# A change to a kernel

A Trainium2 kernel in raw Bass. Each change is traced through the code before it is run; then its result is given, and at the end why.

## The inputs

From the reference program:

~~~python
D_MODEL = 1024
BATCH = 1
SEQ = 256
DEPTH = 2
EPS = 1e-6
SB_HEADS = 8
SB_HEAD_DIM = D_MODEL // 16
SB_WIDTH = SB_HEADS * SB_HEAD_DIM
SB_BLOCK = 128
GLA_HEADS = 4
GLA_DV = D_MODEL // 8
GLA_DK = GLA_DV // 2
GLA_KW = GLA_HEADS * GLA_DK
GLA_VW = GLA_HEADS * GLA_DV
GLA_GATE_RANK = 16
GLA_GATE_NORM = 16.0
GLA_CHUNK = 64
AB_SPLITS = [SB_WIDTH, 2 * SB_WIDTH, 3 * SB_WIDTH,
             3 * SB_WIDTH + GLA_KW, 3 * SB_WIDTH + 2 * GLA_KW,
             3 * SB_WIDTH + 2 * GLA_KW + GLA_VW,
             3 * SB_WIDTH + 2 * GLA_KW + 2 * GLA_VW]
AB_IN = 3 * SB_WIDTH + 2 * GLA_KW + 2 * GLA_VW + GLA_GATE_RANK
AB_MIX = SB_WIDTH + GLA_VW
SGU_WIDTH = 2 * D_MODEL
SGU_GROUPS = 8
SGU_GROUP_DIM = SGU_WIDTH // SGU_GROUPS
SGU_CHUNK = 128
PEER_HEADS = 8
PEER_TOPK = 16
N_KEYS = 128
N_EXPERTS = N_KEYS * N_KEYS
PEER_QDIM = 256
PEER_QHALF = PEER_QDIM // 2
PEER_TOKEN_BLOCK = 128
kernel_name = "hybrid_sb_gla_sgu_peer"
_drawn_inputs = setup_inputs
def setup_inputs(seed: int = 0) -> dict:
    key = jax.random.key(seed)
    ks = jax.random.split(key, 20)
    n_even = (DEPTH + 1) // 2
    n_odd = DEPTH // 2
    nrm = jax.random.normal
    f32 = jnp.float32
    return {
        "x": nrm(ks[0], (BATCH, SEQ, D_MODEL), f32),
        "norm_mix": 1.0 + 0.02 * nrm(ks[1], (DEPTH, D_MODEL), f32),
        "norm_ffn": 1.0 + 0.02 * nrm(ks[2], (DEPTH, D_MODEL), f32),
        "ab_w_in": nrm(ks[3], (n_even, D_MODEL, AB_IN), f32) * D_MODEL ** -0.5,
        "ab_w_alpha2": nrm(ks[4], (n_even, GLA_GATE_RANK, GLA_KW), f32) * GLA_GATE_RANK ** -0.5,
        "ab_b_alpha2": 0.1 * nrm(ks[5], (n_even, GLA_KW), f32),
        "ab_gla_norm": 1.0 + 0.02 * nrm(ks[6], (n_even, GLA_VW), f32),
        "ab_w_out": nrm(ks[7], (n_even, AB_MIX, D_MODEL), f32) * AB_MIX ** -0.5,
        "c_w_in": nrm(ks[8], (n_odd, D_MODEL, 2 * SGU_WIDTH), f32) * D_MODEL ** -0.5,
        "c_v_norm": 1.0 + 0.02 * nrm(ks[9], (n_odd, SGU_WIDTH), f32),
        "c_w_spatial": nrm(ks[10], (n_odd, SGU_GROUPS, SGU_CHUNK, SGU_CHUNK), f32) * SGU_CHUNK ** -0.5,
        "c_b_spatial": 1.0 + 0.02 * nrm(ks[11], (n_odd, SGU_GROUPS, SGU_CHUNK), f32),
        "c_w_out": nrm(ks[12], (n_odd, SGU_WIDTH, D_MODEL), f32) * SGU_WIDTH ** -0.5,
        "peer_w_q": nrm(ks[13], (DEPTH, D_MODEL, PEER_HEADS * PEER_QDIM), f32) * D_MODEL ** -0.5,
        "peer_subkeys": nrm(ks[14], (DEPTH, PEER_HEADS, 2, N_KEYS, PEER_QHALF), f32) * PEER_QHALF ** -0.5,
        "peer_u": nrm(ks[15], (DEPTH, N_EXPERTS, D_MODEL), f32) * D_MODEL ** -0.5,
        "peer_v": nrm(ks[16], (DEPTH, N_EXPERTS, D_MODEL), f32) * PEER_HEADS ** -0.5,
        "final_norm": 1.0 + 0.02 * nrm(ks[17], (D_MODEL,), f32),
    }
def setup_inputs(seed=0):
    import zlib
    import numpy as np
    out = dict(_drawn_inputs(seed))
    spreads = {}
    factors = {}
    for name, (base, spread) in spreads.items():
        noise = np.random.default_rng([zlib.crc32(name.encode()), seed]).standard_normal(out[name].shape)
        drawn = base * np.exp(spread * noise) if base else spread * noise
        out[name] = __import__('jax').numpy.asarray(drawn.astype(out[name].dtype))
    for name, factor in factors.items():
        out[name] = (out[name] * factor).astype(out[name].dtype)
    return out
~~~

## The kernel

This version passes the check below. Parts that the changes do not touch are left out, as marked.

~~~python
import concourse.bass as bass
from concourse import mybir
from collections import namedtuple
from contextlib import ExitStack
P = 128
NBLK = 2
T = P * NBLK
D = 1024
KT = D // P
CH = 512
EPS = 1e-6
SBH, SBD = 8, 64
GH, GDK, GDV, GC = 4, 64, 128, 64
RANK = 16
GATE_NORM = 16.0
SGW, SGG, SGC = 2048, 8, 256
PH, TOPK, NK = 8, 16, 128
NE = PH * TOPK
NEG = -1.0e30
LOWEST = -3.0e38
SLOTS = 8
STEPS = NE
PARTS = 4
PHEADS = PH // PARTS
PQ = 2 * PHEADS
WB = 4
BATCHES = 6
N_CONSTS = 2
N_MASKS = 14
IDENT_MASKS = 2
MIX_COLS, GLA_COLS, ALPHA_COLS, BIAS_COLS = 0, 2 * KT, 2 * KT + GH, 2 * KT + GH + 2
GAIN_COLS = BIAS_COLS + SGG
VNORM_COLS = GAIN_COLS + 3 * KT
N_COLS = VNORM_COLS + SGW // P
LAST_COL = 11
VNORM_COL = 14
def banks_of(kind, args):
    return {"TRANSPOSE": lambda: 2 * len(args[0]), "PROJQK": lambda: 4, "PROJV": lambda: 1,
            "RANK": lambda: 1, "ALPHA": lambda: 1, "GQ": lambda: 1, "GK": lambda: 1, "GG": lambda: 1, "GV": lambda: 1,
            "KD": lambda: 2, "GS": lambda: NBLK, "KV": lambda: 2 if args[0] == 0 else 1, "SOUT": lambda: 1,
            "GLAREAD": lambda: 1, "GLAT": lambda: 1,
            "VEC": lambda: 2, "VVEC": lambda: 2,
            "QPROD": lambda: 1, "QDOT": lambda: 1,
            "ZPROJ": lambda: 1, "MIXG": lambda: 1, "MIXT": lambda: 1, "MIXO": lambda: 1,
            }.get(kind, lambda: 0)()
TAKES = {"HTAKE": "TRANSPOSE", "STAKE": "SOUT", "GLATAKE": "GLAT", "QTAKE": "QPROD", "DTAKE": "QDOT", "QMORE": "QPROD", "ZMORE": "ZPROJ", "OMORE": "MIXO",
         "ZTAKE": "ZPROJ", "GTAKE": "MIXG", "TTAKE": "MIXT", "OTAKE": "MIXO"}
PIECES_OF = {"QMORE": 4, "ZMORE": 2, "OMORE": 2}
def first_chunk_holds(layer, m):
    return layer == 0 and m == 0
def chunks_of(kind, args):
    if kind == "QPROD":
        layer, b, m, heads = args
        return int(layer == 1 or (b == 0 and not first_chunk_holds(layer, m)))
    if kind in ("GG", "GV"):
        return int(kind == "GG" and args[0] == 0)
    return {"PROJQK": 2, "GQ": 1, "WOUT": 2, "ZPROJ": 1, "MIXO": 2}.get(kind, 0)
def in_batch(i):
    if i < 2:
        return [(hd, 0, 0) for hd in range(4 * i, 4 * i + 4)]
    return [(hd, kb, 1) for hd in (2 * i - 4, 2 * i - 3) for kb in range(NBLK)]
STICK_BANK = (0, 1, 2, 3, 0, 1)
GAINS = ("ffn0", "ffn1", "final")
ALL = tuple(range(PHEADS))
TILES = 2 * PHEADS
Z_PIECES = 4
O_PIECES = 8
Z_ORDER = ((4, 5, 6, 7, 0, 1, 2, 3), (3, 2, 4, 5, 6, 7, 0, 1))
LOW_ROOMS = ((0, 1), (2, 3))
SCORES_ROOM, Z_HIGH_ROOM, Z_LOW_ROOM = 4, 5, 6
MORE_ROOMS = (7, 8)
N_ROOMS = 9
TK_PARTS = 6
def gather_with(layer, b, *schedules):
    behind = {}
    for step, stage in (entry for schedule in schedules for entry in schedule):
        behind.setdefault(step, []).append(stage)
    out, at = [("ACC", layer, b)], 0
    for step in range(STEPS):
        if step in behind or step + 1 == STEPS:
            out.append(("GATHER", layer, b, at, step + 1))
            out += behind.get(step, [])
            at = step + 1
    return out
def transposed(norm, *blocks):
    return [("TRANSPOSE", blocks, norm), ("HTAKE", blocks, norm)]
def scored(layer, b, m, heads):
    q = (layer, b, m, heads)
    return [("QPROD", *q)] + [("QMORE", *q, i) for i in range(1, 2 * len(heads))] + [("QTAKE", *q), ("QDOT", *q)]
def projected(at, layer, b, m, gap=2):
    q = (layer, b, m, ALL)
    steps = [int(at + gap * i) for i in range(TILES)]
    done = steps[-1] + 1
    return ([(steps[0], ("QPROD", *q))] + [(steps[i], ("QMORE", *q, i)) for i in range(1, TILES)]
            + [(done, ("QTAKE", *q)), (done + 1, ("QDOT", *q)), (done + 3, ("DTAKE", *q))])
def ranked_now(layer, b, hd):
    out = [("TOPK", layer, b, hd, part) for part in range(TK_PARTS)]
    return out[:4] + [("GEXP", layer, b, hd)] + out[4:]
def ranked(at, layer, b, hd, gap=1):
    out = [(at + gap * part, ("TOPK", layer, b, hd, part)) for part in range(TK_PARTS)]
    return out[:4] + [(at + gap * 4, ("GEXP", layer, b, hd))] + out[4:]
def normed(at, name, b):
    vec = [(at + 1, ("VEC", name, b))] if name in GAINS else []
    return [(at, ("NORM", name, (b,)))] + vec + [(at + 1, ("NMEAN", name, b)), (at + 2, ("NSCALE", name, b))]
def normed_now(name, *blocks):
    return [("NORM", name, blocks)] + [(part, name, b) for b in blocks for part in ("NMEAN", "NSCALE")]
def mixed(at, b, k):
    return [(at, ("MIXG", b, k)), (at + 2, ("GTAKE", b, k)), (at + 3, ("MIXT", b, k)), (at + 5, ("TTAKE", b, k))]
def trunk_for(b, gap, order, between={}):
    out = [(0, ("QKEYS", 1))] if b == 0 else []
    out += [(1, ("ADD", 0, b))] + normed(2, "mix1", b) + [(5, ("TRANSPOSE", (b,), "mix1")), (6, ("HTAKE", (b,), "mix1"))]
    at = 7
    for j in order:
        steps = [int(at + gap * q) for q in range(Z_PIECES)]
        out += [(steps[0], ("ZPROJ", b, j))] + [(steps[q], ("ZMORE", b, j, q)) for q in range(1, Z_PIECES)]
        end = steps[-1]
        at += gap * Z_PIECES
        out += [(end + 1, ("ZTAKE", b, j))]
        if j == 7:
            out += [(end + 2, ("VNORM", b)), (int(at), ("VVEC", b, 0)), (end + 4, ("VMEAN", b)), (end + 5, ("VSCALE", b, 0))]
        elif j < 4:
            if j == 0:
                out += [(int(at), ("VVEC", b, 1)), (int(at) + 1, ("VSCALE", b, 1))]
            if order[0] == 4:
                out += mixed(end, b, j)
            elif j == 0:
                for i, k in enumerate((2, 3, 0)):
                    out += mixed(int(at) + 2 + 2 * i, b, k)
            elif j == 1:
                out += mixed(end + 1, b, j)
        if j in between:
            out += projected(at, 1, *between[j], gap)
            at += gap * TILES
    for n in range(2):
        steps = [int(at + gap * q) for q in range(O_PIECES)]
        out += [(steps[0], ("MIXO", b, n))] + [(steps[q], ("OMORE", b, n, q)) for q in range(1, O_PIECES)]
        at += gap * O_PIECES
        out += [(steps[-1] + 2, ("OTAKE", b, n))]
    at = steps[-1] + 2
    out += normed(at + 1, "ffn1", b) + [(at + 4, ("TRANSPOSE", (b,), "ffn1")), (at + 5, ("HTAKE", (b,), "ffn1"))]
    return sorted(out + projected(at + 5, 1, b, 0, 1.5) + ranked(at + 14, 1, b, 0), key=lambda entry: entry[0])
def ranks_for(b):
    return (ranked(0, 1, b, 1) + projected(1, 1, b, 1, 1.5) + ranked(12, 1, b, 2, 2) + ranked(25, 1, b, 3, 2)
            + ranked(39, 1, b, 4, 2) + ranked(52, 1, b, 5, 2) + ranked(68, 1, b, 6, 2) + ranked(83, 1, b, 7, 2))
def parts_for(b):
    return ranks_for(b) + projected(25, 1, b, 2) + projected(53, 1, b, 3)
def parts_of_layer0():
    out = [(0, ("SOUT", 1)), (1, ("STAKE", 1)), (1, ("GLASTAT", 1)), (2, ("GLAMEAN", 1)), (3, ("GLAOUT", 1)),
           (4, ("GLAT", 1)), (5, ("GLATAKE", 1)), (6, ("SPATIAL",)), (20, ("CAUSAL",))]
    out += [(step, ("OUT", 1, n, q)) for n, steps in enumerate(((2, 3, 6, 7), (4, 5, 8, 9))) for q, step in enumerate(steps)]
    out += ranked(0, 0, 0, 1) + [(10, ("OADD", 1))] + normed(11, "ffn0", 1)
    out += [(15, ("TRANSPOSE", (1,), "ffn0")), (16, ("HTAKE", (1,), "ffn0"))]
    return (out + projected(12, 0, 0, 1, 1) + ranked(20, 0, 0, 2) + ranked(26, 0, 0, 3)
            + projected(27, 0, 0, 2) + ranked(38, 0, 0, 4, 2) + projected(38, 0, 1, 1, 5) + ranked(50, 0, 0, 5, 2)
            + projected(56, 0, 1, 2, 3) + projected(68, 0, 0, 3, 1.5) + ranked(77, 0, 0, 6) + projected(76, 0, 1, 0, 4)
            + ranked(85, 0, 0, 7, 2) + projected(91, 0, 1, 3, 4) + ranked(97, 0, 1, 0, 2) + ranked(108, 0, 1, 1, 2)
            + ranked(120, 0, 1, 2))
def rest_of_layer0():
    return (ranked(2, 0, 1, 3, 2) + ranked(14, 0, 1, 4, 2) + ranked(26, 0, 1, 5, 2) + ranked(37, 0, 1, 6, 2)
            + ranked(48, 0, 1, 7, 2))
PLAN = ([("COLS",)] + normed_now("mix0", 0) + normed_now("mix0", 1) + transposed("mix0", 0, 1)
        + [("PROJQK",), ("STICKZ", 0), ("STICKZ", 1), ("SOFT", 0), ("SOFTLN", 0), ("LOG", 0), ("SOFT", 1), ("SOFTLN", 1),
           ("LOG", 1), ("PROJV", 0), ("RANK",), ("STICKE", 0), ("ALPHA",), ("STICKE", 1), ("GQ",), ("GK",),
           ("GG", 0), ("KD",), ("GG", 1), ("GS",), ("GV", 0), ("QKEYS", 0), ("WOUT",), ("SOUT", 0), ("STAKE", 0), ("KV", 0),
           ("OUT", 0, 0, 0), ("OUT", 0, 0, 1), ("GLAREAD", 0), ("OUT", 0, 1, 0), ("OUT", 0, 1, 1),
           ("GLASTAT", 0), ("GLAMEAN", 0), ("GLAOUT", 0), ("GLAT", 0), ("GLATAKE", 0), ("OUT", 0, 0, 2), ("OUT", 0, 0, 3), ("OUT", 0, 1, 2), ("OUT", 0, 1, 3),
           ("VEC", "ffn0", 0), ("STICKZ", 2), ("STICKZ", 3), ("OADD", 0), *normed_now("ffn0", 0),
           ("TRANSPOSE", (0,), "ffn0"), ("HTAKE", (0,), "ffn0")]
        + scored(0, 0, 0, (0,)) + [("DTAKE", 0, 0, 0, (0,)), ("STICKZ", 4), ("STICKZ", 5), ("SOFT", 2, 3, 4, 5)]
        + ranked_now(0, 0, 0)
        + [("SOFTLN", 2, 3, 4, 5), ("GV", 1), ("PROJV", 1), ("LOG", 2, 3, 4, 5)] + scored(0, 0, 0, (1,))[:-1]
        + [("STICKE", 2), ("STICKE", 3), ("KV", 1), ("QDOT", 0, 0, 0, (1,)), ("DTAKE", 0, 0, 0, (1,)),
           ("STICKE", 4), ("STICKE", 5), ("GLAREAD", 1)]
        + gather_with(0, 0, parts_of_layer0())
        + gather_with(0, 1, trunk_for(0, 1.9, Z_ORDER[0]), rest_of_layer0())
        + gather_with(1, 0, ranks_for(0), trunk_for(1, 1.6, Z_ORDER[1], {4: (0, 2), 0: (0, 3)}))
        + gather_with(1, 1, [(1, ("ADD", 1, 0))], parts_for(1), normed(14, "final", 0) + [(16, ("STORE", 0))])
        + [("FINISH",)])
IDS_ORDER = {stage[1:]: k for k, stage in enumerate(s for s in PLAN if s[0] == "GEXP")}
Place = namedtuple("Place", "bank chunk x_writes banks")
def walk():
    bank = chunk = x_writes = 0
    banks, chunks = {}, {}
    for kind, *args in PLAN:
        first = (TAKES[kind], *args[:PIECES_OF.get(kind, len(args))]) if kind in TAKES else (kind, *args)
        banks[kind, *args] = banks[first] if kind in TAKES else bank
        if first == (kind, *args):
            shared = kind == "QPROD" and args[0] == 0 and args[1] == 1 and args[2] > 0
            chunks[first] = chunks["QPROD", 0, 0, *args[2:]] if shared else chunk
        yield kind, args, Place(banks[kind, *args], chunks.get(first, chunk), x_writes, banks)
        bank += banks_of(kind, args)
        chunk += chunks_of(kind, args)
        x_writes += kind in ("ADD", "OADD") or (kind == "OTAKE" and args[1] == 1)
def half_uses(kind, args, places):
    if kind == "ZPROJ":
        return (places["ZMORE", *args, 1], places["ZMORE", *args, 3])
    if kind == "MIXO":
        return tuple(places["OMORE", *args, q] for q in (1, 3, 5, 7))
    if kind == "QPROD":
        last = (0, 1, *args[2:]) if args[0] == 0 else args
        done = places["QMORE", *last, TILES - 1] if len(args[3]) == PHEADS else places["QTAKE", *args]
        return (done, done)
    return None
def weight_rooms():
    places = {stage: at for at, stage in enumerate(PLAN)}
    last_mix = [max(places["MIXT", b, k] for k in range(4)) for b in range(NBLK)]
    spans = {SCORES_ROOM: [(places["TOPK", 0, 1, PH - 1, TK_PARTS - 1], places["VEC", "final", 0])]}
# ... lines 208 to 217 left out
    for kind, args, at in walk():
        for i in range(chunks_of(kind, args)):
# ... lines 220 to 222 left out
            for half in range(2):
                if uses is None:
                    room, wait = 2 * (n % 2) + half, "used"
                    used_until[room] = places["OUT", 1, i, 3] if kind == "WOUT" else places[name]
                elif name in kept and half in kept_halves[kept[name]]:
                    room, wait = homes[kept[name]][half], None
# ... lines 229 to 235 left out
                    choice = []
                    for r in range(N_ROOMS):
                        free_from, ok = used_until[r], r < SCORES_ROOM
                        for a, z in spans.get(r, ()):
                            if a < begin and until < z:
                                free_from, ok = max(free_from, a), True
                        if ok and free_from < begin and r not in pinned:
                            choice.append((free_from, r))
                    forced = name == ("ZPROJ", 0, 2) and half == 0
                    free_from, room = max(choice, key=lambda c: c[1]) if forced else min(choice)
                    wait = "used" if used_until[room] == free_from else "span"
                    used_until[room] = end
                if wait:
                    fills[room] += 1
                place.append(room)
                number.append(fills[room])
                new.append(wait)
                if half in kept_halves.get(name, ()):
                    pinned.add(room)
            rooms.append(place)
            numbers.append(number)
            fresh.append(new)
            homes[name] = place
    return rooms, numbers, fresh
ROOMS, FILLS, LOADS = weight_rooms()
HALVES = {}
for _stage in PLAN:
    if (_stage[0] == "ZMORE" and _stage[3] == 1) or (_stage[0] == "OMORE" and _stage[3] in (1, 3, 5)):
        HALVES[_stage] = len(HALVES) + 1
BANKS = {}
QUERIES = {}
for _kind, _args, _at in walk():
    BANKS[_kind, *_args] = _at.bank
    if _kind == "QPROD":
        QUERIES[*_args,] = len(QUERIES) % 3
def trunk(nc, x_in, cols, ab_w_in, ab_w_rank, ab_w_alpha2, ab_w_out, c_w_in, c_spatial, c_w_out,
          peer_w_q, peer_keys, peer_uv, out):
    f32, i32, u32 = mybir.dt.float32, mybir.dt.int32, mybir.dt.uint32
    ALU = mybir.AluOpType
    ACT = mybir.ActivationFunctionType
    AX = mybir.AxisListType
    ctx = ExitStack()
    with ctx:
        def sb(name, shape, dt=f32):
            return ctx.enter_context(nc.sbuf_tensor(name, shape, dt))
        def sem(name):
            return ctx.enter_context(nc.semaphore(name))
        x = sb("x", [P, NBLK, D])
        h = sb("h", [P, NBLK, D])
        hT = sb("hT", [P, KT, T])
        mixT = sb("mixT", [P, KT, T])
        weights = sb("weights", [P, 2, KT, CH])
        more = sb("more", [P, 2, KT // 2, CH])
        ring = sb("ring", [P, SLOTS, 2 * D])
        z = sb("z", [P, 2 * SGW])
        scores = sb("scores", [P, 2 * PH * NK])
        scores1 = sb("scores1", [P, 2 * PH * NK])
        stick_masks = sb("stick_masks", [P, 4, P])
        last_decay = sb("last_decay", [P, 2])
        consts = sb("consts", [P, N_COLS])
        keysT = sb("keysT", [P, 2 * PH, NK])
        spatialT = sb("spatialT", [P, SGG, P])
        queries = sb("queries", [P, 3, CH])
        diag = sb("diag", [P, SLOTS, P])
        ident = sb("ident", [P, P])
        digits = sb("digits", [P, TOPK])
        w_alpha = sb("w_alpha", [RANK, GH * GDK])
# ... lines 303 to 321 left out
        acc = [ctx.enter_context(nc.psum_tensor(f"acc{k}", [P, CH], f32)) for k in range(4)]
        work = [ctx.enter_context(nc.psum_tensor(f"work{k}", [P, CH], f32)) for k in range(WB)]
        def slots(k, n=1):
            return ring[:, :, :].rearrange("p a b -> p (a b)")[:, k * D:(k + n) * D]
# ... lines 326 to 331 left out
        before = stick_masks[:, 2, :]
# ... lines 333 to 406 left out
        def await_bank(eng, n):
            eng.wait_ge(full[n % WB], n // WB + 1)
            return work[n % WB]
        def claim_bank(eng, n):
            if n >= WB:
                eng.wait_ge(free[n % WB], n // WB)
            return work[n % WB]
        def await_chunk(eng, n, halves=(0, 1)):
            for half in halves:
                eng.wait_ge(chunk_in[ROOMS[n][half]], 16 * FILLS[n][half])
            return [wide_rooms[ROOMS[n][k // 4]][:, k % 4, :] for k in range(KT)]
        def first_step(layer, b):
            return (2 * layer + b) * STEPS
        def score_rows(layer, b, hd, n=1):
            if (layer, b, hd) == (0, 0, 0):
                return first_scores
            rows = scores1 if (layer, b) == (0, 1) else scores
            return rows[:, 2 * hd * NK:2 * (hd + n) * NK]
        def head_of(tile, b, hd):
            return tile[:, b, hd * TOPK:(hd + 1) * TOPK]
        def halves(bank, n=2):
            return bank[:, :].rearrange("p (j t) -> p j t", j=n)
# ... lines 429 to 431 left out
        def _(sp):
            norms = 0
            room_used = {}
            def filled(n):
                return full[n % WB], n // WB + 1
# ... lines 437 to 450 left out
            for kind, args, at in walk():
# ... lines 452 to 458 left out
                elif kind == "PROJQK":
                    for j in range(2):
                        load_chunk(chunk + j, ab_w_in[j], 2 * [filled(bank + 2 * j + 1)])
                    sp.dma_start(w_rank[:, :, :], ab_w_rank).then_inc(consts_in, 16)
                elif kind == "PROJV" and args[0] == 0:
                    for half in range(2):
                        sp.dma_start(v_chunk[half], ab_w_in[2][:, 4 * half:4 * half + 4, :]).then_inc(v_chunk_in[half], 16)
# ... lines 466 to 469 left out
                elif kind == "GG" and args[0] == 0:
                    load_chunk(chunk, ab_w_in[5], 2 * [filled(BANKS["GG", 1])])
                elif kind == "WOUT":
                    for n in range(2):
                        load_chunk(chunk + n, ab_w_out[n], 2 * [(out_full, 3 + n)])
# ... lines 475 to 482 left out
                elif kind == "QKEYS":
                    if args[0]:
                        sp.wait_ge(*filled(BANKS["QDOT", 0, 1, 3, ALL]))
                    else:
                        sp.wait_ge(act_out, 2)
# ... lines 488 to 509 left out
        def _(pool):
            made = [0]
            def after(ins):
                made[0] += 1
                ins.then_inc(masks, 1)
# ... lines 515 to 537 left out
            for kind, args, at in walk():
# ... lines 539 to 551 left out
                elif kind == "GATHER":
                    layer, b, i0, i1 = args
                    for step in range(i0, i1):
                        t = first_step(layer, b) + step
                        pool.wait_ge(experts_ready, 1 + IDS_ORDER[layer, b, step // TOPK])
                        if t == 2:
                            n = BANKS["GV", 1]
                            pool.wait_ge(full[n % WB], n // WB + 1)
                        elif t == 4:
# ... lines 561 to 568 left out
                        pool.indirect_dma_start(
                            ring[:, t % SLOTS, :], None, uv_rows,
                            bass.IndirectOffsetOnAxis(ap=experts[:, b, step:step + 1], axis=0))\
                            .then_inc(row_in[t % SLOTS], 16)
        @block.scalar
        def _(act):
            links = [0]
            seen = {"dve": 0, "norm": 0, "root": 0}
            def link(ins):
                links[0] += 1
                ins.then_inc(act_link, 1)
                act.wait_ge(act_link, links[0])
            def await_dve():
                seen["dve"] += 1
                act.wait_ge(dve_out, seen["dve"])
            def norm(b, x_writes):
                k = seen["norm"]
                seen["norm"] += 1
                if k < NBLK:
                    act.wait_ge(x_in_sem[b], 16)
                else:
                    act.wait_ge(x_ready, x_writes)
                nc.scalar.activation(h[:, b, :], x[:, b, :], ACT.Square,
                                     accum_out=squares[:, k:k + 1]).then_inc(sq_ready, 1)
            def norm_root():
                k = seen["root"]
                seen["root"] += 1
                act.wait_ge(mean_ready, k + 1)
                nc.scalar.activation(roots[:, 1, k:k + 1], roots[:, 0, k:k + 1], ACT.Sqrt).then_inc(root_ready, 1)
            def take_hT(n, b):
                for half in range(2):
                    w = await_bank(act, n + half)
                    nc.scalar.activation(hT[:, half * 4:half * 4 + 4, b * P:(b + 1) * P], halves(w, 4), ACT.Copy)\
                        .then_inc(free[(n + half) % WB], 1)
            act.dma_start(w_alpha[:, :], ab_w_alpha2).then_inc(consts_in, 16)
            def stick_soft(batches):
                for i in batches:
                    act.wait_ge(scores_full, i + 1)
                    last = nc.scalar.activation(stick[i], acc[STICK_BANK[i]][:, :], ACT.Abs)
                link(last)
                for i in batches:
                    last = nc.scalar.activation(stick[i], stick[i], ACT.Exp, scale=-1.0)
                link(last)
            def stick_ln(batches):
                for i in batches:
                    nc.scalar.activation(stick[i], stick[i], ACT.Ln, bias=1.0).then_inc(soft_ready, 1)
            def stick_prob(i):
                act.wait_ge(exp_ready, i + 1)
                w = acc[STICK_BANK[i]]
                if i < 2:
                    dst = prob0[:, 4 * i:4 * i + 4, :].rearrange("p j t -> p (j t)")
                else:
                    dst = prob1[:, 2 * i - 4:2 * i - 2].rearrange("p j k t -> p (j k t)")
                nc.scalar.activation(dst, w[:, :], ACT.Exp).then_inc(prob_ready, 1)
            for kind, args, at in walk():
# ... lines 624 to 725 left out
                elif kind == "GATHER":
                    layer, b, i0, i1 = args
                    for step in range(i0, i1):
                        k = (first_step(layer, b) + step) % SLOTS
                        act.wait_ge(dots_done, first_step(layer, b) + step + 1)
                        link(nc.scalar.activation(gelus[:, k:k + 1], dots[:, k:k + 1], ACT.Gelu))
                        link(nc.scalar.activation(gelus[:, k:k + 1], gelus[:, k:k + 1], ACT.Copy,
# ... lines 733 to 771 left out
        def _(dve):
# ... lines 773 to 775 left out
            def link(ins):
                links[0] += 1
                ins.then_inc(dve_link, 1)
                dve.wait_ge(dve_link, links[0])
            def await_act():
                seen["act"] += 1
                dve.wait_ge(act_out, seen["act"])
            def norm_mean():
                k = seen["norm"]
                seen["norm"] += 1
                dve.wait_ge(sq_ready, k + 1)
                nc.vector.tensor_scalar(roots[:, 0, k:k + 1], squares[:, k:k + 1], 1.0 / D, EPS, ALU.mult, ALU.add)\
                    .then_inc(mean_ready, 1)
# ... lines 789 to 811 left out
            def take_keys(n0):
                dve.wait_ge(masks, N_MASKS)
                w = halves(await_bank(dve, n0))
                for j in range(2):
                    for r in range(2):
                        rows = slice(64 * r, 64 * r + 64)
                        last = nc.vector.tensor_copy(kz[rows, 2 * j + r, :], w[rows, j, :])
                last.then_inc(free[n0 % WB], 1)
            q_raw, k_raw = scT[:, 0].rearrange("p j t -> p (j t)"), scT[:, 1].rearrange("p j t -> p (j t)")
            def gla_decay():
                await_act()
                link(nc.vector.scalar_tensor_tensor(la, za, 0.0, t1, ALU.min, ALU.subtract))
                for j in range(2):
                    last = nc.vector.tensor_tensor_scan(bc[:, j * T:(j + 1) * T], resets[:, :], la[:, j * T:(j + 1) * T],
                                                        0.0, ALU.mult, ALU.add)
                link(last)
                shape = [P, 2 * T // GC, GC]
                bcc = bc.rearrange("p (c t) -> p c t", t=GC)
                nc.vector.tensor_tensor(t1.rearrange("p (c t) -> p c t", t=GC), bcc[:, :, GC - 1:GC].to_broadcast(shape),
                                        bcc, ALU.subtract).then_inc(dve_out, 1)
            def gla_take(n, dst):
                w = await_bank(dve, n)
                link(nc.vector.tensor_copy(dst, w[:, :]))
                dve.sem_inc(free[n % WB], 1)
            def gla_silu(n, b):
                await_act()
                link(nc.vector.tensor_tensor(gg[b], gg[b], work[n % WB][:, :], ALU.mult))
                dve.sem_inc(free[n % WB], 1)
# ... lines 840 to 870 left out
            def gla_mean(b):
                await_act()
                nc.vector.tensor_scalar(gla_stat[:, b, 1, :], gla_stat[:, b, 0, :], 1.0 / GDV, EPS, ALU.mult, ALU.add)\
                    .then_inc(dve_out, 1)
            def gla_norm(n, b):
                await_act()
                link(nc.vector.reciprocal(gla_stat[:, b, 1, :], gla_stat[:, b, 2, :]))
                w = work[n % WB]
                for hd in range(GH):
                    cols = slice(hd * GDV, (hd + 1) * GDV)
                    last = nc.vector.scalar_tensor_tensor(og[b][:, cols], w[:, cols], gla_stat[:, b, 1, hd:hd + 1],
                                                          gg[b][:, cols], ALU.mult, ALU.mult)
                last.then_inc(free[n % WB], 1)
            def stick_log(i):
                dve.wait_ge(soft_ready, i + 1)
                w, s = acc[STICK_BANK[i]], stick[i]
                shape = [P, 4, P] if i < 2 else [P, 2, P]
                own = s.rearrange("p (j t) -> p j t", t=P) if i < 2 else s.rearrange("p (j k t) -> p j k t", k=2, t=P)[:, :, 1, :]
                last = nc.vector.scalar_tensor_tensor(s, w[:, :], 0.0, s, ALU.max, ALU.add)
                link(last)
                nc.vector.tensor_tensor(own, own, before.unsqueeze(1).to_broadcast(shape), ALU.mult).then_inc(log_ready, 1)
            def stick_mask(i):
                dve.wait_ge(sums_full, i + 1)
                w = acc[STICK_BANK[i]]
                shape = [P, 4, P] if i < 2 else [P, 2, P]
                own = halves(w, 4) if i < 2 else w[:, :].rearrange("p (j k t) -> p j k t", k=2, t=P)[:, :, 1, :]
                nc.vector.tensor_tensor(own, own, beyond.unsqueeze(1).to_broadcast(shape), ALU.add).then_inc(exp_ready, 1)
            def top_first(values, out_v, out_i, rows):
                for k in range(rows):
                    last = nc.vector.max(out_v[:, k, 0:8], values[:, k, :])
                link(last)
                for k in range(rows):
                    nc.vector.max_index(out_i[:, k, 0:8], out_v[:, k, 0:8], values[:, k, :])
                for k in range(rows):
                    last = nc.vector.match_replace(values[:, k, :], out_v[:, k, 0:8], values[:, k, :], LOWEST)
                link(last)
            def top_second(values, out_v, out_i, rows):
                for k in range(rows):
                    last = nc.vector.max(out_v[:, k, 8:16], values[:, k, :])
                link(last)
                for k in range(rows):
                    last = nc.vector.max_index(out_i[:, k, 8:16], out_v[:, k, 8:16], values[:, k, :])
                link(last)
            def pair_sums(rows):
                shape = [P, TOPK, TOPK]
                link(nc.vector.tensor_tensor(rows.rearrange("p (a c) -> p a c", a=TOPK),
                                             top[:, 0, :].unsqueeze(2).to_broadcast(shape),
                                             top[:, 1, :].unsqueeze(1).to_broadcast(shape), ALU.add))
            def ranks():
                nc.vector.tensor_scalar(digit[:, 0, :], where[:, :], 4, None, ALU.logical_shift_right)
                nc.vector.tensor_scalar(digit[:, 1, :], where[:, :], 15, None, ALU.bitwise_and)
                link(nc.vector.tensor_copy(topf[:, :, :], topi[:, :, :]))
                link(nc.vector.tensor_copy(digitf[:, :, :], digit[:, :, :]))
            def pick(rows, q):
                hot = rows.rearrange("p (n a) -> p n a", a=TOPK)
                shape = [P, TOPK, TOPK]
                link(nc.vector.tensor_tensor(hot, digitf[:, q, :].unsqueeze(2).to_broadcast(shape),
                                             digits[:, :].unsqueeze(1).to_broadcast(shape), ALU.is_equal))
                link(nc.vector.tensor_tensor(hot, hot, topf[:, q, :].unsqueeze(1).to_broadcast(shape), ALU.mult))
                link(nc.vector.tensor_reduce(picked[:, q, :], hot, AX.X, ALU.add))
            def expert_ids(layer, b, hd):
                link(nc.vector.tensor_scalar(picked[:, 0, :], picked[:, 0, :], float(NK), float(layer * NK * NK),
                                             ALU.mult, ALU.add))
                nc.vector.tensor_tensor(head_of(experts, b, hd), picked[:, 0, :], picked[:, 1, :], ALU.add)\
                    .then_inc(experts_ready, 1)
            def gate_shift(b, hd):
                nc.vector.tensor_tensor(head_of(gates, b, hd), best[:, :], best[:, 0:1].to_broadcast([P, TOPK]),
                                        ALU.subtract).then_inc(gate_shifted, 1)
            def gate_norm(layer, b, hd):
                g = head_of(gates, b, hd)
                dve.wait_ge(gate_exp, 1 + IDS_ORDER[layer, b, hd])
                link(nc.vector.tensor_reduce(gsum[:, 0:1], g, AX.X, ALU.add))
                link(nc.vector.reciprocal(gsum[:, 1:2], gsum[:, 0:1]))
                link(nc.vector.tensor_tensor(g, g, gsum[:, 1:2].to_broadcast([P, TOPK]), ALU.mult))
            for kind, args, at in walk():
# ... lines 946 to 999 left out
                elif kind == "NSCALE":
                    norm_scale(args[1], args[0])
                elif kind == "DTAKE":
                    layer, b, m, heads = args
                    for hd in heads:
# ... lines 1005 to 1029 left out
                elif kind == "GATHER":
                    layer, b, i0, i1 = args
                    for step in range(i0, i1):
                        t = first_step(layer, b) + step
                        k = t % SLOTS
                        dve.wait_ge(row_in[k], 16 * (t // SLOTS + 1))
# ... lines 1036 to 1094 left out
        def _(pe):
            seen = {"norm": 0}
            def transpose(dst, src):
                return nc.tensor.matmul(dst, src, ident[:, :], is_transpose=True, start=True, stop=True)
            def make_hT(n, b):
                seen["norm"] += 1
                pe.wait_ge(h_ready, seen["norm"])
                for half in range(2):
                    w = claim_bank(pe, n + half)
                    for c in range(4):
                        k = half * 4 + c
                        last = transpose(w[:, c * P:(c + 1) * P], h[:, b, k * P:(k + 1) * P])
                    last.then_inc(full[(n + half) % WB], 1)
            def fill_transposed(n, src):
                w = claim_bank(pe, n)
                for c in range(4):
                    last = transpose(w[:, c * P:(c + 1) * P], src[:, c * P:(c + 1) * P])
                last.then_inc(full[n % WB], 1)
            def spread(n0, col):
                pe.wait_ge(cols_in, 16)
                for n in range(2):
                    w = claim_bank(pe, n0 + n)
                    for i in range(4):
                        at = col + 4 * n + i
                        last = nc.tensor.matmul(w[:, i * P:(i + 1) * P], consts[:, at:at + 1].to_broadcast([P, P]),
                                                ident[:, :], start=True, stop=True)
                    last.then_inc(full[(n0 + n) % WB], 1)
            def own_copies(n, count):
                for k in range(n, n + count):
                    pe.wait_ge(free[k % WB], k // WB + 1)
            def wide(n, wt, cols, tiles=range(CH // P)):
                width = cols.stop - cols.start
                per = CH // width
                for i, t in enumerate(tiles):
                    if i % per == 0:
                        w = claim_bank(pe, n + i // per)
                    dst = w[:, i % per * width:(i % per + 1) * width]
                    for k in range(KT):
                        last = nc.tensor.matmul(dst, wt[k][:, t * P:(t + 1) * P], hT[:, k, cols],
                                                start=(k == 0), stop=(k == KT - 1))
                    if i % per == per - 1 or i == len(tiles) - 1:
                        last.then_inc(full[(n + i // per) % WB], 1)
            def tall(n, chunk, src, b, q=0, pieces=1):
                ks = range(q * KT // pieces, (q + 1) * KT // pieces)
                wt = await_chunk(pe, chunk, sorted({k // 4 for k in ks}))
                w = work[n % WB] if q else claim_bank(pe, n)
                for k in ks:
                    last = nc.tensor.matmul(w[:, :], src[:, k, b * P:(b + 1) * P], wt[k],
                                            start=(k == 0), stop=(k == KT - 1))
                if q == pieces - 1:
                    last.then_inc(full[n % WB], 1)
                elif q == pieces // 2 - 1:
                    last.then_inc(half_used, 1)
            def query_tile(n, chunk, layer, b, m, heads, i=0):
                if first_chunk_holds(layer, m):
                    pe.wait_ge(first_chunk_in, 16)
                    wt = [first_chunk[:, k, :] for k in range(KT)]
                else:
                    wt = await_chunk(pe, chunk)
                w = work[n % WB] if i else claim_bank(pe, n)
                t = 2 * heads[0] + i
                for k in range(KT):
                    last = nc.tensor.matmul(w[:, i * P:(i + 1) * P], wt[k][:, t * P:(t + 1) * P],
                                            hT[:, k, b * P:(b + 1) * P], start=(k == 0), stop=(k == KT - 1))
                if i == 2 * len(heads) - 1:
                    last.then_inc(full[n % WB], 1)
            def sgu_out(n, chunk, b, q=0):
# ... lines 1162 to 1165 left out
                each = 2 * KT // O_PIECES
                wt = await_chunk(pe, chunk + i, (each * q % KT // 4,))
                w = work[n % WB] if q else claim_bank(pe, n)
                for k in range(each * q, each * (q + 1)):
                    last = nc.tensor.matmul(w[:, :], mixT1[:, kh * KT + k % KT, :], wt[k % KT],
                                            start=(k == 0), stop=(k == 2 * KT - 1))
                if q == O_PIECES - 1:
# ... lines 1173 to 1175 left out
            def values(n, b):
                w = claim_bank(pe, n)
                for half in range(2):
                    pe.wait_ge(v_chunk_in[half], 16)
                    for k in range(4):
                        kk = 4 * half + k
                        last = nc.tensor.matmul(w[:, :], hT[:, kk, b * P:(b + 1) * P], v_chunk[half][:, k, :],
                                                start=(kk == 0), stop=(kk == KT - 1))
                last.then_inc(full[n % WB], 1)
            def gate_input(n):
                w = claim_bank(pe, n)
                pe.wait_ge(consts_in, 16 * N_CONSTS)
                for k in range(KT):
                    last = nc.tensor.matmul(w[0:RANK, 0:T], w_rank[:, k, :], hT[:, k, :], start=(k == 0), stop=(k == KT - 1))
                last.then_inc(full[n % WB], 1)
            def gate_logits(n):
                w = claim_bank(pe, n)
                for j in range(2):
                    last = nc.tensor.matmul(w[:, j * T:(j + 1) * T], w_alpha[:, j * P:(j + 1) * P], alphaT[:, :],
                                            start=True, stop=True)
                last.then_inc(full[n % WB], 1)
            def gla_keys(n0):
                pe.wait_ge(gla_in, 1)
                for k in range(2):
                    w = claim_bank(pe, n0 + k)
                    pairs = [(c, j) for c in ((0, 1) if k == 0 else (2,)) for j in range(2)]
                    for at, (c, j) in enumerate(pairs):
                        last = transpose(w[:, at * P:(at + 1) * P], kdz[:, c, j, :])
                    last.then_inc(full[(n0 + k) % WB], 1)
            def gla_sums(n0, chunks):
                for n, c in enumerate(chunks, n0):
                    w = claim_bank(pe, n)
                    for j in range(2):
                        last = nc.tensor.matmul(w[:, j * T:(j + 1) * T], kd[:, c, j, :],
                                                v_g[c // 2][:, j * T:(j + 1) * T], start=True, stop=True)
                    last.then_inc(full[n % WB], 1)
            def gla_scores(n0):
                for b in range(NBLK):
                    w = claim_bank(pe, n0 + b)
                    for hd in range(GH):
                        last = nc.tensor.matmul(w[:, hd * P:(hd + 1) * P], kin[:, hd // 2, b * P:(b + 1) * P],
                                                qz[:, hd, b * P:(b + 1) * P], start=True, stop=True)
                    last.then_inc(full[(n0 + b) % WB], 1)
            def gla_values(n, b):
                w = claim_bank(pe, n)
                for k in range(KT):
                    if k % (KT // 2) == 0:
                        pe.wait_ge(gv_chunk_in, 16 * (2 * k // KT + 1))
                    last = nc.tensor.matmul(w[:, :], hT[:, k, b * P:(b + 1) * P], gv_chunk[:, k, :],
                                            start=(k == 0), stop=(k == KT - 1))
                last.then_inc(full[n % WB], 1)
# ... lines 1227 to 1240 left out
            def stick_score(i):
                if i == 4:
                    pe.wait_ge(x_ready, 1)
                w = acc[STICK_BANK[i]]
                for k, (hd, kb, qb) in enumerate(in_batch(i)):
                    last = nc.tensor.matmul(w[:, k * P:(k + 1) * P], kz[:, hd, kb * P:(kb + 1) * P],
                                            qT[:, hd // 2, qb * P:(qb + 1) * P],
                                            start=(k == 0), stop=True, skip_group_check=True)
                last.then_inc(scores_full, 1)
            def stick_sums(i):
                pe.wait_ge(masks, N_MASKS)
                pe.wait_ge(log_ready, i + 1)
                w, s = acc[STICK_BANK[i]], stick[i]
                last = nc.tensor.matmul(w[:, :], suffix[:, 0, :], s, start=False, stop=True, skip_group_check=True)
                if i >= 2:
                    for j in range(2):
                        last = nc.tensor.matmul(w[:, 2 * j * P:(2 * j + 1) * P], suffix[:, 1, :],
                                                s[:, (2 * j + 1) * P:(2 * j + 2) * P], start=False, stop=True,
                                                skip_group_check=True)
                last.then_inc(sums_full, 1)
            def stick_out(n, b):
                pe.wait_ge(prob_ready, BATCHES if b else 2)
                w = claim_bank(pe, n)
                for j in range(4):
                    for r in range(2):
                        hd = 2 * j + r
                        rows, cols = slice(64 * r, 64 * r + 64), slice(hd * SBD, (hd + 1) * SBD)
                        for kb in range(b + 1):
                            prob = prob1[:, hd, kb, :] if b else prob0[:, hd, :]
                            last = nc.tensor.matmul(w[rows, j * P:(j + 1) * P], v_sb[:, kb, cols], prob,
                                                    start=(kb == 0), stop=(kb == b))
                last.then_inc(full[n % WB], 1)
            pe.wait_ge(masks, IDENT_MASKS)
            for kind, args, at in walk():
                bank, chunk = at.bank, at.chunk
                if kind == "PROJQK":
                    for k in range(2):
                        wide(bank + 2 * k, await_chunk(pe, chunk + k), slice(0, T))
                elif kind == "PROJV":
                    values(bank, args[0])
                elif kind == "STICKZ":
                    if args[0] == 0:
                        own_copies(at.banks["PROJQK",], 4)
                    stick_score(args[0])
                elif kind == "STICKE":
                    stick_sums(args[0])
                elif kind == "RANK":
                    gate_input(bank)
                elif kind == "ALPHA":
                    own_copies(at.banks["RANK",], 1)
                    gate_logits(bank)
                elif kind == "GQ":
                    wide(bank, await_chunk(pe, chunk), slice(0, T), range(0, 2))
                elif kind == "GK":
                    wide(bank, await_chunk(pe, at.chunk - 1), slice(0, T), range(2, 4))
                elif kind == "GG":
                    tall(bank, chunk - args[0], hT, args[0])
                elif kind == "GV":
                    gla_values(bank, args[0])
                elif kind == "KD":
                    gla_keys(bank)
                elif kind == "GS":
                    gla_scores(bank)
                elif kind == "KV":
                    own_copies(at.banks["KD",], 2)
                    own_copies(BANKS["GV", args[0]], 1)
                    gla_sums(bank, (0, 1) if args[0] == 0 else (2,))
                elif kind == "SOUT":
                    own_copies(at.banks["PROJV", args[0]], 1)
                    stick_out(bank, args[0])
                elif kind == "GLAREAD":
                    own_copies(BANKS["GV", args[0]], 1)
                    gla_out(bank, args[0])
                elif kind == "GLAT":
                    b = args[0]
                    own_copies(at.banks["GLAREAD", b], 1)
                    fill_transposed(bank, og[b])
                elif kind == "OUT":
                    b, n, q = args
                    own_copies(BANKS["GLAT" if q >= 2 else "SOUT", b], 1)
                    wt = await_chunk(pe, at.chunk - 2 + n, (q // 2,))
                    for k in range(q * KT // 4, (q + 1) * KT // 4):
                        last = nc.tensor.matmul(acc[2 * b + n][:, :], mixT[:, k, b * P:(b + 1) * P], wt[k],
                                                start=(k == 0), stop=(k == KT - 1))
                    if q == 3:
                        last.then_inc(out_full, 1)
                elif kind == "TRANSPOSE":
                    for k, b in enumerate(args[0]):
                        make_hT(bank + 2 * k, b)
                elif kind == "HTAKE":
                    own_copies(bank, 2 * len(args[0]))
                elif kind == "QPROD":
                    query_tile(bank, chunk, *args)
                elif kind == "QMORE":
                    query_tile(bank, chunk, *args)
                elif kind == "QDOT":
                    layer, b, m, heads = args
                    pe.wait_ge(keys_in, 16 * (layer + 1))
                    own_copies(BANKS["QPROD", *args], 1)
                    w = claim_bank(pe, bank)
                    for t in range(2 * len(heads)):
                        last = nc.tensor.matmul(w[:, t * P:(t + 1) * P], queries[:, QUERIES[*args,], t * P:(t + 1) * P],
                                                keysT[:, 4 * m + 2 * heads[0] + t, :], start=True, stop=True)
                    last.then_inc(full[bank % WB], 1)
                elif kind == "ACC":
                    layer, b = args
                    pe.wait_ge(x_ready, at.x_writes)
                    if (layer, b) == (0, 0):
                        pe.wait_ge(prob_ready, BATCHES)
                    for n in range(2):
                        nc.tensor.matmul(acc[2 * b + n][:, :], ident[:, :], x[:, b, n * CH:(n + 1) * CH],
                                         start=True, stop=True)
                elif kind == "GATHER":
                    layer, b, i0, i1 = args
                    for step in range(i0, i1):
                        pe.wait_ge(diag_ready, first_step(layer, b) + step + 1)
                        k = (first_step(layer, b) + step) % SLOTS
                        for n in range(2):
                            last = nc.tensor.matmul(acc[2 * b + n][:, :], diag[:, k, :],
                                                    ring[:, k, D + n * CH:D + (n + 1) * CH],
                                                    start=False, stop=True, skip_group_check=True)
                            if n == 0 and first_step(layer, b) + step + 1 == first_step(2, 0):
                                last.then_inc(first_half_full, 1)
                        last.then_inc(rows_used, 1)
# ... lines 1365 to 1391 left out
def kernel(**inputs):
# ... lines 1393 to 1396 left out
    def chunks(w):
        k, n = w.shape
        return w.reshape(k // D, KT, P, n // CH, CH).transpose(0, 3, 2, 1, 4)
# ... lines 1400 to 1420 left out
    for name, a in laid.items():
        a = _np.ascontiguousarray(a)
        arrays[f"in_{name}"] = a
        args.append(nc.dram_tensor(f"in_{name}", a.shape, _mybir.dt.from_np(a.dtype), kind="ExternalInput").ap())
    out = nc.dram_tensor("out", (1, T, D), _mybir.dt.float32, kind="ExternalOutput").ap()
# ... lines 1426 to 1429 left out
~~~

## The check

Each version is built for the chip and then run in the instruction-level simulator with its race detector on. The run must end, and the outputs must be finite and agree with the reference within bounds. A version can fail by a data race, a semaphore race, a deadlock, NaN or inf, wrong values, a read of memory that it has not written, or a refusal by the build. The simulator fills memory that was never written with NaN and refuses most reads of bytes that still belong to an earlier tile.

## Change 1, to the kernel above

~~~diff
--- before.py
+++ after.py
@@ -147,11 +147,11 @@
 def parts_of_layer0():
     out = [(0, ("SOUT", 1)), (1, ("STAKE", 1)), (1, ("GLASTAT", 1)), (2, ("GLAMEAN", 1)), (3, ("GLAOUT", 1)),
            (4, ("GLAT", 1)), (5, ("GLATAKE", 1)), (6, ("SPATIAL",)), (20, ("CAUSAL",))]
-    out += [(step, ("OUT", 1, n, q)) for n, steps in enumerate(((2, 3, 6, 7), (4, 5, 8, 9))) for q, step in enumerate(steps)]
-    out += ranked(0, 0, 0, 1) + [(10, ("OADD", 1))] + normed(11, "ffn0", 1)
-    out += [(15, ("TRANSPOSE", (1,), "ffn0")), (16, ("HTAKE", (1,), "ffn0"))]
-    return (out + projected(12, 0, 0, 1, 1) + ranked(20, 0, 0, 2) + ranked(26, 0, 0, 3)
-            + projected(27, 0, 0, 2) + ranked(38, 0, 0, 4, 2) + projected(38, 0, 1, 1, 5) + ranked(50, 0, 0, 5, 2)
+    out += [(step, ("OUT", 1, n, q)) for n, steps in enumerate(((3, 6, 9, 18), (20, 22, 24, 26))) for q, step in enumerate(steps)]
+    out += ranked(0, 0, 0, 1) + [(27, ("OADD", 1))] + normed(28, "ffn0", 1)
+    out += [(36, ("TRANSPOSE", (1,), "ffn0")), (37, ("HTAKE", (1,), "ffn0"))]
+    return (out + projected(10, 0, 0, 1, 1.75) + ranked(20, 0, 0, 2) + ranked(26, 0, 0, 3)
+            + projected(28, 0, 0, 2, 1.9) + ranked(38, 0, 0, 4, 2) + projected(38, 0, 1, 1, 5) + ranked(50, 0, 0, 5, 2)
             + projected(56, 0, 1, 2, 3) + projected(68, 0, 0, 3, 1.5) + ranked(77, 0, 0, 6) + projected(76, 0, 1, 0, 4)
             + ranked(85, 0, 0, 7, 2) + projected(91, 0, 1, 3, 4) + ranked(97, 0, 1, 0, 2) + ranked(108, 0, 1, 1, 2)
             + ranked(120, 0, 1, 2))
@@ -168,9 +168,9 @@
            ("TRANSPOSE", (0,), "ffn0"), ("HTAKE", (0,), "ffn0")]
         + scored(0, 0, 0, (0,)) + [("DTAKE", 0, 0, 0, (0,)), ("STICKZ", 4), ("STICKZ", 5), ("SOFT", 2, 3, 4, 5)]
         + ranked_now(0, 0, 0)
-        + [("SOFTLN", 2, 3, 4, 5), ("GV", 1), ("PROJV", 1), ("LOG", 2, 3, 4, 5)] + scored(0, 0, 0, (1,))[:-1]
-        + [("STICKE", 2), ("STICKE", 3), ("KV", 1), ("QDOT", 0, 0, 0, (1,)), ("DTAKE", 0, 0, 0, (1,)),
+        + [("SOFTLN", 2, 3, 4, 5), ("GV", 1), ("PROJV", 1), ("LOG", 2, 3, 4, 5), ("STICKE", 2), ("KV", 1), ("STICKE", 3),
            ("STICKE", 4), ("STICKE", 5), ("GLAREAD", 1)]
+        + scored(0, 0, 0, (1,)) + [("DTAKE", 0, 0, 0, (1,))]
         + gather_with(0, 0, parts_of_layer0())
         + gather_with(0, 1, trunk_for(0, 1.9, Z_ORDER[0]), rest_of_layer0())
         + gather_with(1, 0, ranks_for(0), trunk_for(1, 1.6, Z_ORDER[1], {4: (0, 2), 0: (0, 3)}))
@@ -266,6 +266,8 @@
 QUERIES = {}
 for _kind, _args, _at in walk():
     BANKS[_kind, *_args] = _at.bank
+    if _kind == "WOUT":
+        OUT_CHUNK = _at.chunk
     if _kind == "QPROD":
         QUERIES[*_args,] = len(QUERIES) % 3
 def trunk(nc, x_in, cols, ab_w_in, ab_w_rank, ab_w_alpha2, ab_w_out, c_w_in, c_spatial, c_w_out,
@@ -1318,7 +1320,7 @@
                 elif kind == "OUT":
                     b, n, q = args
                     own_copies(BANKS["GLAT" if q >= 2 else "SOUT", b], 1)
-                    wt = await_chunk(pe, at.chunk - 2 + n, (q // 2,))
+                    wt = await_chunk(pe, OUT_CHUNK + n, (q // 2,))
                     for k in range(q * KT // 4, (q + 1) * KT // 4):
                         last = nc.tensor.matmul(acc[2 * b + n][:, :], mixT[:, k, b * P:(b + 1) * P], wt[k],
                                                 start=(k == 0), stop=(k == KT - 1))
~~~

### Trace

1. The hunks, in order.
 - `parts_of_layer0`: the `OUT` pieces of block 1 move from steps 2–9 to 3, 6, 9, 18 (acc[2]) and 20, 22, 24, 26 (acc[3]). `OADD` goes 10→27, `normed` 11→28, `TRANSPOSE`/`HTAKE` 15/16→36/37. `projected(0,0,1)` starts at 10 with gap 1.75, and `projected(0,0,2)` at 28 with gap 1.9.
 - `PLAN`: the head-1 scores move behind the second stick part. `KV 1` now stands between `STICKE 2` and `STICKE 3`.
 - The `QUERIES` loop adds a global `OUT_CHUNK`.
 - `OUT` on TensorE reads chunk `OUT_CHUNK + n` instead of `at.chunk - 2 + n`.

2. Steps of the two projections. `TILES = 2 * PHEADS` is 4.
 - `projected(10,…,1.75)` gives 10, 11, 13, 15, then `QTAKE` 16, `QDOT` 17, `DTAKE` 19. Before, 12, 13, 14, 15 gave the same 16, 17, 19.
 - `projected(28,…,1.9)` gives 28, 29, 31, 33, then 34, 35, 37. Before, 27, 29, 31, 33 gave the same 34, 35, 37.
 So the writes of scores keep their steps. `ranked(20,0,0,2)` follows `DTAKE` at 19, and `ranked(38,0,0,4)` follows `DTAKE` at 37.

3. Chunk numbers. `PROJQK` takes 0 and 1, `GQ` 2, `GG 0` 3 and `WOUT` 4 and 5. `walk` yields the chunk before adding, so `OUT_CHUNK` is 4. For `OUT 0` the counter is 6 and 6-2 is 4, the same. With `QPROD(0,0,1)` at step 10 the counter is 7 from there on, so the old expression would give 5 at step 18. `OUT_CHUNK + n` stays 4 or 5. The name is set at module level before `trunk` is called.

4. Does a room of `WOUT` get refilled before the late `OUT` pieces read it? `used_until[room] = places["OUT", 1, i, 3]` is computed from the new PLAN. A later chunk may take the room only under `free_from < begin`. The loader's gate is `2 * [(out_full, 3 + n)]`. `out_full` is incremented at q == 3 in the order (0,0), (0,1), (1,0), (1,1), so 3 is step 18 and 4 is step 26. The order of increments is unchanged.

5. Is there a room left for `QPROD(0,0,1)`, which now begins while rooms 0–3 hold `WOUT`? An empty `choice` would make `min(choice)` raise. Rooms 4–8 depend on `spans`, whose entries are partly left out. `min(choice)` prefers the room that has been free longest, so a room with an earlier span start was already preferred over 0–3, if one was open. The deciding lines of `weight_rooms` and `load_chunk` are left out, and this place stays the main uncertainty. For `QPROD(0,0,2)` at 28 both `OUT` ends (18, 26) lie before its stage.

6. Banks. Let a be the bank of the head-0 `QPROD`.
 - Head-0 `QDOT` a+1, `GV 1` a+2, `PROJV 1` a+3, `KV 1` a+4, `GLAREAD 1` a+5.
 - Head-1 `QPROD` a+6, head-1 `QDOT` a+7, `SOUT 1` a+8, `GLAT` a+9.
 - `QPROD(0,0,1)` a+10, its `QDOT` a+11, `QPROD(0,0,2)` a+12.
 - `VEC` at step 29 a+13 and a+14, `QDOT(0,0,2)` a+15, `TRANSPOSE` a+16 and a+17, `QPROD(0,1,1)` a+18, its `QDOT` a+19.
 Every `claim_bank(n)` waits for the release of n-4, so check whether each releasing stage stands earlier in PLAN.

7. Claims, first to last.
 - a+4 needs the head-0 `QTAKE`, and a+5 its `DTAKE`; both stand before `GV 1`.
 - a+6 needs the copy of `GV 1`, which `KV 1` already awaited. a+7 needs that of `PROJV 1`.
 - a+8 needs the release of `KV 1`, and `SOUT` is behind it.
 - a+9 needs `GLAREAD`, released by `GLAOUT` at 3, before `GLAT` at 4.
 - a+10 needs `QTAKE` of head 1. a+11 needs its `DTAKE`, before the gather.
 - a+12 needs the release of `SOUT 1`, awaited by `OUT 1` through `own_copies`.
 - a+13 needs `GLATAKE` (5). a+14 needs `QTAKE` (16). a+15 needs `DTAKE` (19). a+16 needs `QTAKE` (34).
 - a+17 and a+18 need the `VEC` banks, whose consumer by the plan is `NSCALE` at 30 (`norm_scale` left out).
 - a+19 needs `DTAKE` (37).
 No claim waits on a later stage.

8. Does `VEC` inside the open query accumulation disturb it? `query_tile` writes bank a+12 in tiles at 28, 29, 31 and 33, while `spread` writes a+13 and a+14. The Trainium skill's PSUM page says a first matmul clears bits only in its own bank and quadrants, so bank a+12 is untouched. Inside a+12 each tile finishes its eight k before the next one starts, in disjoint columns.

9. The same question for acc[2] and acc[3]. `OUT(1,0,·)` spreads over steps 3–18 with `start` only at k == 0, and `GATHER` for block 0 writes acc[0] and acc[1] meanwhile. Different banks, so neither clears the other. The stick batches 2 and 3 used acc[2] and acc[3]. `ACC` at (0,0) waits `prob_ready, BATCHES`, so their ScalarE reads are complete before step 3.

10. The stick reorder. TensorE: `stick_sums(2)`, `KV 1`, `stick_sums(3)`. VectorE: `stick_mask(2)`, its part of `KV 1`, `stick_mask(3)`. Each waits on `log_ready`, `sums_full` and `exp_ready` with i + 1, and the batches keep their order 2, 3, 4, 5. `KV 1` awaits the copies of `KD` and `GV 1`, made earlier. `gla_carry` is left out, yet its stage keeps its order relative to `GV 1` and `GLAREAD 1`, so paired counters such as `act_out` see the same sequence of GLA stages.

11. Head-1 scores after the stick part. `query_tile` waits `first_chunk_in, 16` and reads hT of block 0, which nothing rewrites before block 0's next `HTAKE`. `QDOT` awaits the copy of its query, and `DTAKE` stands before `ranked(0,0,0,1)` at step 0. The QPROD order is unchanged, so `QUERIES` slots remain 0, 1, 2, 0. If first_chunk shares ring slots, the Pool guards at t 2, 4 and on (partly left out) would have to cover this read.

12. Late residual and transposition. `OUT(1,1,3)` is issued after gather step 26, `OADD` follows at 27, and `NORM` at 28 waits `x_ready` with the count from `walk`, still 2. `TRANSPOSE` at 36 waits `h_ready`, and `HTAKE` at 37 has TensorE await both copies. In step 37 `HTAKE` comes from the first list, and `QPROD(0,1,1)` is at 38, so hT of block 1 is ready. The order of NORM stages is unchanged, so `squares` columns and `seen` agree. VectorE's gather up to step 27 needs nothing from `OADD`.

13. Could expert ids run dry? `GEXP` of heads 1, 2 and 3 stays at steps 4, 24 and 30, so `IDS_ORDER` and Pool's waits at steps 16, 32 and 48 meet the same schedule.

14. Weighing: no printed line shows a cycle, a stale read or a shared bank. The riskiest access is the late `OUT` read of `WOUT` rooms up to step 26. It is closed by `used_until[room] = places["OUT", 1, i, 3]` with the gate `(out_full, 3 + n)` and by `OUT_CHUNK`. The residual doubt is the unseen room choice for the query chunks, which would fail in the build or as a hang. The forecast is a pass.

Verdict before the run: it passes the check (chance of passing: 81 in 100).

### Result

The version passed the check. It also gave the right result on a Trainium2 chip.

## Why change 1 passed

A near version deadlocked:

~~~text
DeadlockException: Deadlock detected!
simulate(): machine quiescent with 39 timeline(s) still parked — deadlock:
  core 0 I-10077: parked on SemWait { wait: SyncWait { sync_type: semaphore, id: 105, ant_name: Some("bank_free1"), wait_mode: sem_ge_imm, wait_value: Some(11), wait_reg: None }, receive_overhead_ns: 29 }
  core 0 I-101: parked on SemWait { wait: SyncWait { sync_type: semaphore, id: 100, ant_name: Some("bank_full0"), wait_mode: sem_ge_imm, wait_value: Some(15), wait_reg: None }, receive_overhead_ns: 0 }
[cut]
~~~

From that version to this one:

~~~diff
--- before.py
+++ after.py
@@ -150,5 +150,5 @@
     out += [(step, ("OUT", 1, n, q)) for n, steps in enumerate(((3, 6, 9, 18), (20, 22, 24, 26))) for q, step in enumerate(steps)]
     out += ranked(0, 0, 0, 1) + [(27, ("OADD", 1))] + normed(28, "ffn0", 1)
-    out += [(32, ("TRANSPOSE", (1,), "ffn0")), (33, ("HTAKE", (1,), "ffn0"))]
+    out += [(36, ("TRANSPOSE", (1,), "ffn0")), (37, ("HTAKE", (1,), "ffn0"))]
     return (out + projected(10, 0, 0, 1, 1.75) + ranked(20, 0, 0, 2) + ranked(26, 0, 0, 3)
             + projected(28, 0, 0, 2, 1.9) + ranked(38, 0, 0, 4, 2) + projected(38, 0, 1, 1, 5) + ranked(50, 0, 0, 5, 2)
~~~

The fragile place is bank 45, which the transpose of block 1 claims (its first bank here, its second in the near version). Counting `banks_of` through PLAN, `QPROD` (0,0,2) takes bank 41, the `VEC` pair 42 and 43, its `QDOT` 44, and `TRANSPOSE` 45 and 46. Since 45 - `WB` = 41, `claim_bank` for 45 waits for `free[1]` to reach 11, which the copy of bank 41 (`QTAKE`) supplies. TensorE raises `full` for bank 41 only with tile `i == 2 * len(heads) - 1`, at gather step 33; `QTAKE` follows at 34. With `(36, ("TRANSPOSE", (1,), "ffn0"))` both precede the claim.

The near version placed `TRANSPOSE` at 32, so it took banks 44 and 45. TensorE claimed 45 before its own tile of step 33, which alone could complete bank 41, and waited on itself. `bank_free1` with value 11 fits exactly. The message does not name the stage: `own_copies` in that `QDOT` would wait for the same value, but stands behind the transpose, so TensorE stops at the claim first. The `bank_full0` wait is presumably a consequence.

The starting kernel transposed at 15, also inside an open query (tiles 12 to 15), but there banks 42 and 43 reused `GLAT` and the first `VEC` bank. The rule comes from the code: one in-order instruction stream must not claim a bank whose release needs that stream's later work.

The trace in hindsight. The forecast was right. Step 7 decided it with "a+16 needs `QTAKE` (34)": with a = 29 that is bank 45 needing bank 41, the very wait the near version never met. Step 14 ranked the late `OUT` read of the `WOUT` rooms as riskiest, whereas the near version broke on the transpose claim that step 7 had closed. Steps 5, 7, 10 and 11 leaned on left-out lines (`weight_rooms`, `load_chunk`, `norm_scale`, `gla_carry`, the Pool guards); the pass settles these for this schedule, the room choice for the query chunks included.

To carry over. When a stage moves in a plan that hands out PSUM banks in rotation, renumber the banks and check that the bank `WB` places earlier is both completed and copied by stages that stand before the new claim. A tile sequence still open on TensorE across that claim is the case to look for.
